# A change to a kernel

A Trainium2 kernel in raw Bass. Each change is traced through the code before it is run; then its result is given, and at the end why.

## The inputs

From the reference program:

~~~python
D_MODEL = 1024
BATCH = 1
SEQ = 4096
DEPTH = 1
DEC_BATCH = 8
DEC_SEQ = 8
PAST_LEN = 2048
PAGE_SIZE = 128
D_MIX = D_MODEL
D_LRU = 3 * D_MODEL // 8
LRU_BLOCKS = 6
LRU_BLOCK = D_LRU // LRU_BLOCKS
CONV_W = 4
RG_C = 8.0
D_SSM = D_MODEL // 4
SSM_GROUP = 16
SSM_GROUPS = D_SSM // SSM_GROUP
SSM_STATE = 64
D_ATT = D_MIX - D_LRU - D_SSM
HEAD_DIM = 64
N_HEADS = D_ATT // HEAD_DIM
DILATED = ((128, 1), (512, 4), (2048, 16))
WINDOW_MAX = 2048
D_IN = 2 * D_LRU + 2 * D_SSM + 4 * D_ATT
SPLITS = (D_LRU, 2 * D_LRU, 2 * D_LRU + D_SSM, 2 * D_LRU + 2 * D_SSM,
          2 * D_LRU + 2 * D_SSM + D_ATT, 2 * D_LRU + 2 * D_SSM + 2 * D_ATT,
          2 * D_LRU + 2 * D_SSM + 3 * D_ATT)
EPS = 1e-6
NEG_INF = -1e30
kernel_name = 'hymba_style_rglru_s5_dilated_decoder_step'
~~~

The reference program's inputs, by name, type and shape:

~~~text
x_prompt: float32 [1, 4096, 1024]
x_sample: float32 [8, 8, 1024]
state_conv: float32 [1, 8, 3, 384]
state_lru: float32 [1, 8, 384]
state_ssm_re: float32 [1, 8, 16, 64]
state_ssm_im: float32 [1, 8, 16, 64]
cache_k: float32 [1, 8, 2048, 6, 64]
cache_v: float32 [1, 8, 2048, 6, 64]
norm_g: float32 [1, 1024]
w_in: float32 [1, 1024, 2816]
conv_w: float32 [1, 4, 384]
conv_b: float32 [1, 384]
w_r: float32 [1, 6, 64, 64]
b_r: float32 [1, 384]
w_i: float32 [1, 6, 64, 64]
b_i: float32 [1, 384]
lru_lambda: float32 [1, 384]
ssm_lambda_re: float32 [1, 16, 64]
ssm_lambda_im: float32 [1, 16, 64]
ssm_log_dt: float32 [1, 16, 64]
ssm_b_re: float32 [1, 16, 64, 16]
ssm_b_im: float32 [1, 16, 64, 16]
ssm_c_re: float32 [1, 16, 16, 64]
ssm_c_im: float32 [1, 16, 16, 64]
ssm_d: float32 [1, 256]
glu_w: float32 [1, 256, 256]
glu_b: float32 [1, 256]
q_norm_g: float32 [1, 64]
k_norm_g: float32 [1, 64]
out_norm_g: float32 [1, 1024]
w_out: float32 [1, 1024, 1024]
~~~

## The kernel

This version passes the check below. Parts that the changes do not touch are left out, as marked.

~~~python
from contextlib import ExitStack
import numpy as np
import concourse.bass as bass
from concourse import mybir
F32 = mybir.dt.float32
F32R = mybir.dt.float32r
ALU = mybir.AluOpType
ACT = mybir.ActivationFunctionType
AX = mybir.AxisListType
ds = bass.ds
P = 128
D = 1024
# ... lines 13 to 15 left out
SMP = NS * TS
# ... lines 17 to 31 left out
def peeled(eng, n, body, lead=1, tail=1):
    for i in range(lead):
        body(i, i == 0, False)
    with eng.Fori(lead, n - tail, 1) as i:
        body(i, False, False)
    for i in range(n - tail, n):
        body(i, False, i == n - 1)
def hold(eng, keep, sem, value):
    if not isinstance(value, int):
# ... lines 41 to 57 left out
TB = 256
NB = SEQ // TB
SUB = TB // P
def project_attention(nc, top, t, keep):
    with ExitStack() as ctx:
# ... lines 63 to 70 left out
        x_tok = f.sb("x_tok", [P, SUB, D])
        sq_sum = f.sb("sq_sum", [P, 2, SUB])
        rs = f.sb("rs_a", [P, 2, SUB])
# ... lines 74 to 98 left out
        def _(sp):
# ... lines 100 to 114 left out
            def stores(blk, first):
                for s in range(SUB):
                    tile = blk * SUB + s
                    store(tile, s, ds(tile * P, P), P)
                    if not (first and s == 0):
                        store_turned(tile - 1, (s + 1) % 2, ds((tile - 1) * P, P), P)
            def body(i, first, last):
                for j in range(2):
# ... lines 123 to 125 left out
                    sp.dma_start(x_raw[:, j], t["xT_p"][:, :, ds((2 * i + j) * TB, TB)]).then_inc(x_loaded[j], 16)
                    if not (first and j == 0):
                        hold(sp, keep, squared, SUB * (2 * i + j))
                    src = t["x_p"].rearrange("(n p) d -> p n d", p=P)
                    sp.dma_start(x_tok[:], src[:, ds((2 * i + j) * SUB, SUB)]).then_inc(tok_loaded, 16)
# ... lines 131 to 135 left out
            hold(sp, keep, squared, SUB * NB)
            sp.dma_start(x_tok[0:SMP, 0], t["x_s"]).then_inc(tok_loaded, 16)
            stores(NB - 1, False)
            store(NT, 0, slice(SEQ, SEQ + SMP), SMP)
            store_turned(NT - 1, 1, slice(SEQ - P, SEQ), P)
            store_turned(NT, 0, slice(SEQ, SEQ + SMP), SMP)
# ... lines 142 to 151 left out
        def _(pe):
            def products(tile, j, s, rows, free_count):
# ... lines 154 to 156 left out
                for c in range(3):
                    for k in range(KT):
# ... lines 159 to 161 left out
                        cols = slice(c * 512, c * 512 + 512)
# ... lines 163 to 175 left out
            def body(i, first, last):
                for j in range(2):
                    pe.wait_ge(x_split, 2 * i + j + 1)
                    for s in range(SUB):
                        tile = (2 * i + j) * SUB + s
                        early = first and j == 0
                        products(tile, j, s, P, None if early else tile - 1)
                        if not (early and s == 0):
                            turn(tile - 1, (s + 1) % 2, P, None if (early and s == 1) else tile - 1)
# ... lines 185 to 190 left out
        def _(act):
# ... lines 192 to 194 left out
            def split(nth, j, n):
                act.wait_ge(x_loaded[j], (nth + 1) * 16)
                act.activation(x_hi[:, j, :, 0:n], x_raw[:, j, :, 0:n], ACT.Copy).then_inc(x_hi_done, 1)
            def squares(blk, j, tiles, rows):
                act.wait_ge(tok_loaded, (blk + 1) * 16)
                for s in range(tiles):
                    act.activation(x_tok[0:rows, s], x_tok[0:rows, s], ACT.Square,
                                   accum_out=sq_sum[0:rows, j, s:s + 1]).then_inc(squared, 1)
# ... lines 203 to 214 left out
            def body(i, first, last):
                for j in range(2):
                    blk = 2 * i + j
                    early = first and j == 0
                    squares(blk, j, SUB, P)
                    sqrt_rs(blk, j, P, SUB)
                    act.wait_ge(rs_ready, blk + 1)
                    for s in range(SUB):
                        tile = blk * SUB + s
                        if not early:
                            act.wait_ge(vg_stored[s], 32 * blk)
                            act.wait_ge(qk_normed, tile - 1)
                        if s == 0:
                            if not early:
                                act.wait_ge(z_done, blk * SUB)
                            split(i + j, (j + 1) % 2, SMP if last and j else TB)
                        copy_out(tile, j, s, P)
                        qk_sqrt(tile, s, P)
            split(0, 0, TB)
            peeled(act, NB // 2, body)
            squares(NB, 0, 1, SMP)
# ... lines 236 to 242 left out
        def _(v):
# ... lines 244 to 253 left out
            def inv_rms(blk, j, rows, tiles, col):
                v.wait_ge(squared, blk * SUB + tiles)
# ... lines 256 to 289 left out
            def body(i, first, last):
                for j in range(2):
                    blk = 2 * i + j
                    early = first and j == 0
                    inv_rms(blk, j, P, SUB, ds(blk * SUB, SUB))
                    for s in range(SUB):
                        tile = blk * SUB + s
                        if s == 0:
                            if not early:
                                v.wait_ge(z_done, blk * SUB)
                            lows(blk + 1, (j + 1) % 2, SMP if last and j else TB)
                        qk_norm(tile, s, P, None if early else blk)
                        if not (early and s == 0):
                            turned_copy(tile - 1, (s + 1) % 2, P, None if early or (first and s == 0) else blk - 1 + s)
            lows(0, 0, TB)
            peeled(v, NB // 2, body)
            inv_rms(NB, 0, SMP, 1, slice(NT, NT + 1))
# ... lines 307 to 309 left out
def project_recurrent(nc, top, t, keep):
    with ExitStack() as ctx:
# ... lines 312 to 319 left out
        rs_wide = f.sb("rs_wide", [P, SUB, P])
# ... lines 321 to 330 left out
        ug = f.sb("ug", [P, SUB, 2 * D_SSM])
# ... lines 332 to 341 left out
        tok_ps = f.ps("tok_ps", [P, SUB, 512])
# ... lines 343 to 349 left out
        rs_spread, rs_turned, rs_copied = f.sem("rs_spread"), f.sem("rs_turned"), f.sem("rs_copied")
        ch_done, xa_out, ga_out = f.sem("ch_done"), f.sem("xa_out"), f.sem("ga_out")
        tok_done, tok_out = f.sem("tok_done"), f.sem("tok_out")
        ug_stored = [f.sem(f"ug_stored{j}") for j in range(SUB)]
# ... lines 354 to 356 left out
        ss_done, ss_root, y_done = f.sem("ss_done"), f.sem("ss_root"), f.sem("ya_done")
# ... lines 358 to 367 left out
        def _(sp):
# ... lines 369 to 384 left out
            def load(nth, j, at):
                if not (isinstance(nth, int) and nth == 0):
                    hold(sp, keep, x_split, 2 * nth + j - 1)
                sp.dma_start(x_raw4[:, j], t["xT_p"][:, :, ds(at, TB)]).then_inc(x_loaded[j], 16)
            def store_tokens(blk, s, at, rows):
                hold(sp, keep, tok_out, SUB * blk + s + 1)
# ... lines 391 to 397 left out
            def body(i, first, last):
                for j in range(2):
# ... lines 400 to 403 left out
                        sp.wait_ge(x_split, NB - 1)
                        sp.dma_start(x_raw4[:, 0, :, 0:SMP], t["xT_s"]).then_inc(x_loaded[0], 16)
                    for s in range(SUB):
                        store_tokens(b, s, ds(b * TB + s * P, P), P)
                    if not first:
                        store_y(b - 2, j, ds((b - 2) * TB, TB), TB)
            peeled(sp, NB // 2, body, 2)
            store_tokens(NB, 0, slice(SEQ, SEQ + SMP), SMP)
            store_y(NB - 2, 0, ds((NB - 2) * TB, TB), TB)
            store_y(NB - 1, 1, ds((NB - 1) * TB, TB), TB)
            sp.dma_start(t["conv_p"], xa[:, 1, :, TB:]).then_inc(state_out, 16)
            sp.dma_start(t["lru_p"], carry[:]).then_inc(state_out, 16)
            store_y(NB, 0, slice(SEQ, SEQ + SMP), SMP)
            sp.wait_ge(samp2, 5)
            sp.dma_start(t["lru_s"], h_s[:]).then_inc(state_out, 16)
            for c in range(LT):
                sp.dma_start(t["conv_s"][:, c], xs[:, c, :, TS:]).then_inc(state_out, 16)
            sp.wait_ge(state_out, 48 + 16 * LT)
            sp.wait_ge(ug_stored[0], 16 * (NB + 1))
            sp.wait_ge(ug_stored[1], 16 * NB)
            sp.wait_ge(y_stored[0], 16 * (NB // 2 + 1))
            sp.wait_ge(y_stored[1], 16 * (NB // 2))
        @block.gpsimd
        def _(pool):
            nc.gpsimd.memset(wg[:], 0.0).then_inc(setup, 1)
            nc.gpsimd.memset(ones[:], 1.0).then_inc(setup, 1)
            nc.gpsimd.memset(eps[:], EPS).then_inc(setup, 1)
            def scale(b, nth, j, n):
                pool.wait_ge(x_loaded[j], 16 * (nth + 1))
                pool.wait_ge(rs_copied, b + 1)
                for k in range(KT):
                    last = nc.gpsimd.tensor_tensor(x_raw4[:, j, k, 0:n], x_raw4[:, j, k, 0:n], rs_row[:, j, 0:n], ALU.mult)
                last.then_inc(x_scaled, 1)
            scale(0, 0, 0, TB)
            def body(i, first, last):
                for j in range(2):
                    b = 2 * i + j
                    scale(b + 1, i + j, (j + 1) % 2, SMP if last and j else TB)
            peeled(pool, NB // 2, body, 2)
        @block.tensor
        def _(pe):
            def spread_rows(b, j, n):
                pe.wait_ge(rs_spread, b + 1)
                for s in range(-(-n // P)):
                    rows = min(P, n - s * P)
                    last = pe.matmul(row_ps[:, s * P:s * P + rows], rs_wide[0:rows, s, :],
                                     keep["ident"][0:rows, 0:rows], start=(s == 0), stop=True, skip_group_check=True)
                last.then_inc(rs_turned, 1)
            def channels(b, j, c, n):
                for k in range(KT):
                    out = ch_ps[:, c % LT, 0:n]
                    cols = slice(c * P, c * P + P)
                    pe.matmul(out, w_hi[:, k, cols], x_hi[:, j, k, 0:n], start=(k == 0), stop=False)
                    pe.matmul(out, w_hi[:, k, cols], x_lo[:, j, k, 0:n], start=False, stop=False)
                    last = pe.matmul(out, w_lo[:, k, cols], x_hi[:, j, k, 0:n], start=False, stop=(k == KT - 1))
                last.then_inc(ch_done, 1)
            def tokens(j, s, rows):
                for k in range(KT):
                    xh = x_hi[:, j, k, s * P:s * P + rows]
                    out = tok_ps[0:rows, s]
                    cols = slice(2 * D_LRU, D_R)
                    pe.matmul(out, xh, w_hi[:, k, cols], start=(k == 0), stop=False)
                    pe.matmul(out, xh, w_lo[:, k, cols], start=False, stop=False)
                    last = pe.matmul(out, x_lo[:, j, k, s * P:s * P + rows], w_hi[:, k, cols], start=False, stop=(k == KT - 1))
                last.then_inc(tok_done, 1)
            def gates(b, j, n):
                for c in range(LT):
                    pe.wait_ge(conv_done, LT * b + c + 1)
                    if not (isinstance(b, int) and b == 0 and c < 2):
                        pe.wait_ge(gates_out, LT * b + max(c - 1, 0))
                    for m in range(2):
                        last = pe.matmul(gate_ps[:, c % 2, m * TB:m * TB + n],
                                         wg[:, m, c], xc[:, j, c, 0:n], start=True, stop=True)
                    last.then_inc(gates_done, 1)
            def sum_squares(b, j, n):
                pe.wait_ge(squared, LT * (b + 1))
                for c in range(LT):
                    last = pe.matmul(row_ps[:, TB:TB + n], ones[:], sg[:, j, c, 0:n], start=(c == 0), stop=(c == LT - 1))
                last.then_inc(ss_done, 1)
            pe.wait_ge(setup, 3)
# ... lines 484 to 500 stand in the diff
                    pe.wait_ge(xa_out, LT * b + c + 1)
                    channels(b, j, LT + c, n)
                for s in range(-(-n // P)):
# ... lines 504 to 520 stand in the diff
        @block.scalar
        def _(act):
            for k in range(KT):
                act.wait_ge(w_scaled, k + 1)
                act.activation(w_hi[:, k], x_raw[:, k % 2, 0:D_R], ACT.Copy).then_inc(w_hi_done, 1)
            act.wait_ge(ini, 16 * 16)
            act.activation(lam[:, 0], vec[:, 3], ACT.Abs).then_inc(setup_act, 1)
            act.wait_ge(setup_act, 1)
            act.activation(lam[:, 0], lam[:, 0], ACT.Exp, scale=-1.0).then_inc(setup_act, 1)
            act.wait_ge(setup_act, 2)
            act.activation(lam[:, 0], lam[:, 0], ACT.Ln, bias=1.0).then_inc(setup_act, 1)
            act.wait_ge(setup_act, 4)
            def copy_rows(b, j, n):
                act.wait_ge(rs_turned, b + 1)
                act.activation(rs_row[:, j, 0:n], row_ps[:, 0:n], ACT.Copy).then_inc(rs_copied, 1)
            def split(b, j, n):
                act.wait_ge(x_scaled, b + 1)
                act.activation(x_hi[:, j, :, 0:n], x_raw4[:, j, :, 0:n], ACT.Copy).then_inc(x_hi_done, 1)
            def gate_functions(b, j, n):
                for c in range(LT):
                    act.wait_ge(gates_done, LT * b + c + 1)
                    if not (isinstance(b, int) and b == 0):
                        act.wait_ge(lru, lru_count(b - 1, L_SCAN, c))
                    act.activation(r[:, c, 0:n], gate_ps[:, c % 2, 0:n], ACT.Sigmoid, bias=vec[:, 1, c:c + 1]).then_inc(samp, 1)
                    act.activation(ig[:, c, 0:n], gate_ps[:, c % 2, TB:TB + n], ACT.Sigmoid, bias=vec[:, 2, c:c + 1]).then_inc(gates_out, 1)
                for c in range(LT):
                    act.wait_ge(samp, LT * b + c + 1)
                    act.activation(r[:, c, 0:n], r[:, c, 0:n], ACT.Tanh, scale=lam[:, 1, c:c + 1]).then_inc(tanh_done, 1)
            def roots(b, j, n):
                for c in range(LT):
                    act.wait_ge(lru, lru_count(b, L_ADD, c))
                    act.activation(r[:, c, 0:n], r[:, c, 0:n], ACT.Sqrt).then_inc(root_done, 1)
            def squares(b, j, n):
                for c in range(LT):
                    act.wait_ge(lru, lru_count(b, L_Y, c))
                    act.activation(sg[:, j, c, 0:n], g[:, j, c, 0:n], ACT.Square).then_inc(squared, 1)
            def norm_root(b, n):
                act.wait_ge(ss_done, b + 1)
                if not (isinstance(b, int) and b == 0):
                    act.wait_ge(y_done, LT * b)
                act.activation(inv[:, 0:n], row_ps[:, TB:TB + n], ACT.Sqrt, scale=1.0 / D_LRU, bias=eps[:]).then_inc(ss_root, 1)
# ... lines 562 to 571 stand in the diff
                        act.wait_ge(conv_done, LT * (b - 1) + 1)
# ... lines 573 to 580 stand in the diff
                        act.wait_ge(y_done, LT * (b - 2) + c + 1)
                    act.activation(g[:, j, c, 0:n], ch_ps[:, c, 0:n], ACT.Copy).then_inc(ga_out, 1)
                for c in range(LT):
                    act.wait_ge(ga_out, LT * b + c + 1)
# ... lines 585 to 594 stand in the diff
                    rows = min(P, n)
                    act.wait_ge(tok_done, SUB * b + s + 1)
# ... lines 597 to 609 stand in the diff
            squares(NB, 0, SMP)
            norm_root(NB, SMP)
        @block.vector
        def _(v):
            v.wait_ge(gain_loaded, 16)
            for k in range(KT):
                v.wait_ge(w_loaded[k % 2], 16 * (k // 2 + 1))
                stage = x_raw[:, k % 2, 0:D_R]
                v.tensor_scalar(stage, stage, gain[:, k:k + 1], None, ALU.mult).then_inc(w_scaled, 1)
                v.wait_ge(w_hi_done, k + 1)
                v.tensor_tensor(w_lo[:, k], stage, w_hi[:, k].bitcast(F32), ALU.subtract).then_inc(w_split, 1)
            v.wait_ge(ini, 16 * 16)
            v.wait_ge(setup_act, 3)
            v.tensor_scalar(lam[:, 2], vec[:, 3], -1.0, 0.0, ALU.mult, ALU.max).then_inc(conv, 1)
            v.wait_ge(conv, 1)
            v.tensor_tensor(lam[:, 2], lam[:, 2], lam[:, 0], ALU.add).then_inc(conv, 1)
            v.wait_ge(conv, 2)
            v.tensor_scalar(lam[:, 1], lam[:, 2], RG_C / 2, None, ALU.mult).then_inc(setup_act, 1)
            v.wait_ge(setup, 3)
            def spread(b, n, cols):
                if not (isinstance(b, int) and b == 0):
                    v.wait_ge(rs_turned, b)
                for s in range(-(-n // P)):
                    rows = min(P, n)
                    last = v.tensor_scalar(rs_wide[0:rows, s], ones[0:rows], keep["rs"][0:rows, cols(s)], None, ALU.mult)
                last.then_inc(rs_spread, 1)
            def lows(b, j, n):
                v.wait_ge(x_hi_done, b + 1)
                v.tensor_tensor(x_lo[:, j, :, 0:n], x_raw4[:, j, :, 0:n], x_hi[:, j, :, 0:n].bitcast(F32),
                                ALU.subtract).then_inc(x_split, 1)
            NCONV = 3 * LT + 1
            def convolve(b, nth, j, is_first, src, out):
                base = NCONV * b + 2
                if src is None:
                    v.wait_ge(xa_out, LT * (b + 1))
                    if is_first:
                        v.memset(xa[:, j, :, 0:CONV_W - 1], 0.0).then_inc(conv, 1)
                    else:
                        v.tensor_copy(xa[:, j, :, 0:CONV_W - 1], xa[:, (j + 1) % 2, :, TB:]).then_inc(conv, 1)
                    v.wait_ge(conv, base + 1)
                    src = lambda c, k: xa[:, j, c, k:k + TB]
                for c in range(LT):
                    v.tensor_scalar(out(c), src(c, 0), cw[:, c, 0:1], vec[:, 0, c:c + 1], ALU.mult, ALU.add).then_inc(conv, 1)
                for k in range(1, CONV_W):
                    for c in range(LT):
                        v.wait_ge(conv, base + 1 + LT * (k - 1) + c + 1)
                        v.scalar_tensor_tensor(out(c), src(c, k), cw[:, c, k:k + 1], out(c), ALU.mult,
                                               ALU.add).then_inc(conv if k < CONV_W - 1 else conv_done, 1)
            def recur(b, j, n, is_first, sample):
                def step(kind, op):
                    for c in range(LT):
                        if kind > 0:
                            v.wait_ge(lru, lru_count(b, kind - 1, c))
                        op(c).then_inc(lru, 1)
                R, Q, I = (lambda c: r[:, c, 0:n]), (lambda c: q[:, c, 0:n]), (lambda c: ig[:, c, 0:n])
                X, G, S = (lambda c: xc[:, j, c, 0:n]), (lambda c: g[:, j, c, 0:n]), (lambda c: sg[:, j, c, 0:n])
                v.wait_ge(tanh_done, LT * (b + 1))
                step(L_ADD, lambda c: v.tensor_scalar(Q(c), R(c), 1.0, None, ALU.add))
                step(L_REC, lambda c: v.reciprocal(Q(c), Q(c)))
                v.wait_ge(root_done, LT * (b + 1))
                step(L_MUL, lambda c: v.scalar_tensor_tensor(R(c), R(c), 2.0, Q(c), ALU.mult, ALU.mult))
                if is_first:
                    v.wait_ge(lru, lru_count(b, L_MUL, LT - 1))
                    v.memset(r[:, :, 0:1], 1.0).then_inc(samp2, 1)
                    v.wait_ge(samp2, 1)
                step(L_A, lambda c: v.tensor_scalar(Q(c), Q(c), 2.0, -1.0, ALU.mult, ALU.add))
                step(L_I, lambda c: v.tensor_tensor(R(c), R(c), I(c), ALU.mult))
                step(L_X, lambda c: v.tensor_tensor(R(c), R(c), X(c), ALU.mult))
                if sample:
                    v.wait_ge(lru, lru_count(b, L_X, LT - 1))
                    a0 = q[:, :, 0:n].rearrange("p c (n k) -> p c n k", k=TS)[:, :, :, 0]
                    x0 = r[:, :, 0:n].rearrange("p c (n k) -> p c n k", k=TS)[:, :, :, 0]
                    v.tensor_tensor(h_s[:], h_s[:], a0, ALU.mult).then_inc(samp2, 1)
                    v.wait_ge(samp2, 2)
                    v.tensor_tensor(x0, x0, h_s[:], ALU.add).then_inc(samp2, 1)
                    v.memset(a0, 0.0).then_inc(samp2, 1)
                    v.wait_ge(samp2, 4)
                if not (is_first or sample):
                    v.wait_ge(carried, b)
                step(L_SCAN, lambda c: v.tensor_tensor_scan(
                    X(c), Q(c), R(c), 0.0 if is_first or sample else carry[:, c:c + 1], ALU.mult, ALU.add))
                if not sample:
                    v.wait_ge(lru, lru_count(b, L_SCAN, LT - 1))
                    v.tensor_copy(carry[:], xc[:, j, :, TB - 1]).then_inc(carried, 1)
                v.wait_ge(silu_sig, LT * (b + 1))
                step(L_G, lambda c: v.tensor_tensor(G(c), G(c), S(c), ALU.mult))
                step(L_Y, lambda c: v.tensor_tensor(G(c), G(c), X(c), ALU.mult))
            def norm(b, nth, j, n):
                v.wait_ge(ss_root, b + 1)
                v.reciprocal(inv[:, 0:n], inv[:, 0:n]).then_inc(inv_done, 1)
                v.wait_ge(inv_done, b + 1)
                if not (isinstance(b, int) and b < 2):
                    v.wait_ge(y_stored[j], 16 * nth)
                for c in range(LT):
# ... lines 704 to 719 stand in the diff
                for j in range(2):
                    main(2 * i + j, i, j, TB, first and j == 0, first and j == 1, first, last)
            peeled(v, NB // 2, body, 2)
            norm(NB - 2, NB // 2 - 1, 0, TB)
            v.tensor_copy(xs[:, :, :, 0:3], conv_s[:]).then_inc(conv, 1)
            v.wait_ge(conv, NCONV * NB + 3)
            v.wait_ge(xa_out, LT * (NB + 1))
            convolve(NB, 0, 0, False, lambda c, k: xs[:, c, :, k:k + TS],
                     lambda c: xc[:, 0, c, 0:SMP].rearrange("p (n k) -> p n k", k=TS))
            recur(NB - 1, 1, TB, False, False)
            norm(NB - 1, NB // 2 - 1, 1, TB)
            recur(NB, 0, SMP, False, True)
            v.tensor_copy(h_s[:], xc[:, 0, :, 0:SMP].rearrange("p c (n k) -> p c n k", k=TS)[:, :, :, TS - 1]).then_inc(samp2, 1)
            norm(NB, NB // 2, 0, SMP)
UNROLL = 4
ROUNDS = SEQ // P // UNROLL
O_ROW = D_ATT + 2 * HEADS
class Tile:
    def __init__(self, level, i, s):
        dil = LEVELS[level][1]
        self.level, self.s, self.dil = level, s, dil
        self.u = ROUNDS * UNROLL * level + UNROLL * i + s
        self.nth = ROUNDS * level + i
        here = isinstance(i, int) and i == 0
        self.half = (here and s == 0, here, s % 2 == 0)[level]
        self.start = (P * UNROLL * i + P * s, P * dil * i + s, 2 * i + s // 2 + P * dil * (s % 2))[level]
def for_tiles(eng, visit):
    before = [None, None]
    for level in range(len(LEVELS)):
        lead = (1, 2, 1)[level]
        def body(i):
            for s in range(UNROLL):
                if s >= 2:
                    back = Tile(level, i, s - 2)
                elif isinstance(i, int) and i == 0:
                    back = before[s]
                else:
                    back = Tile(level, i - 1, s + 2)
                visit(Tile(level, i, s), back)
        for i in range(lead):
            body(i)
        with eng.Fori(lead, ROUNDS, 1) as i:
            body(i)
        before = [Tile(level, ROUNDS - 1, 2), Tile(level, ROUNDS - 1, 3)]
    for tile in before:
        visit(None, tile)
def attend(nc, top, t, keep):
    with ExitStack() as ctx:
        f = Frame(nc, ctx)
        qT = f.sb("qT", [P, PAIRS, SEQ])
        kT = f.sb("kT", [P, PAIRS, SEQ])
        bias = f.sb("bias", [P, len(LEVELS), HEADS, 2 * P])
        q = f.sb("q_tiles", [P, UNROLL, PAIRS, P])
        k = f.sb("k_tiles", [P, UNROLL, PAIRS, 2 * P])
        v = f.sb("v_tiles", [P, UNROLL, 2, D_ATT])
        p = f.sb("p", [P, 2, HEADS, 2 * P])
        pT = f.sb("pT", [P, HEADS, 2, P])
        o = f.sb("o", [P, UNROLL, O_ROW])
        s_ps = f.ps("s_ps", [P, 2, 1024])
        t_ps = f.ps("pT_ps", [P, PAIRS, 512])
        o_ps = f.ps("o_ps", [P, 512])
        qk_loaded = f.sem("qk_loaded")
        v_loaded = [f.sem(f"v_loaded{j}") for j in range(UNROLL)]
        o_stored = [f.sem(f"o_stored{j}") for j in range(UNROLL)]
        qk_copied = f.sem("qk_copied")
        s_done, scored, p_done = f.sem("s_done"), f.sem("scored"), f.sem("p_done")
        p_turned, pT_out, pv_done, o_out = f.sem("p_turned"), f.sem("pT_out"), f.sem("pv_done"), f.sem("o_out")
        block = ctx.enter_context(nc.Block())
        def keys(tile):
            n = P if tile.half else 2 * P
            return ds(tile.start - (0 if tile.half else P * tile.dil), n, step=tile.dil), n
        @block.sync
        def _(sp):
            for h in range(PAIRS):
                sp.dma_start(qT[:, h], t["qkT_all"][:, h, 0:SEQ]).then_inc(qk_loaded, 16)
                sp.dma_start(kT[:, h], t["qkT_all"][:, PAIRS + h, 0:SEQ]).then_inc(qk_loaded, 16)
            sp.dma_start(bias[:], t["bias_p"]).then_inc(qk_loaded, 16)
            def visit(tile, back):
                if tile is not None:
                    if not (isinstance(tile.nth, int) and tile.nth == 0):
                        hold(sp, keep, pv_done, tile.u - UNROLL + 1)
                    own = ds(tile.start, P, step=tile.dil)
                    if tile.half:
                        for c in range(2):
                            cols = slice(c * D_ATT // 2, (c + 1) * D_ATT // 2)
                            sp.dma_start(v[:, tile.s, 1, cols], t["v_all"][own, cols]).then_inc(v_loaded[tile.s], 16)
                    else:
                        prev = ds(tile.start - P * tile.dil, P, step=tile.dil)
                        sp.dma_start(v[:, tile.s, 0], t["v_all"][prev, :]).then_inc(v_loaded[tile.s], 16)
                        sp.dma_start(v[:, tile.s, 1], t["v_all"][own, :]).then_inc(v_loaded[tile.s], 16)
                if back is not None:
                    hold(sp, keep, o_out, back.u + 1)
                    sp.dma_start(t["o_all"][back.level][ds(back.start, P, step=back.dil), :],
# ... lines 813 to 817 left out
        def _(pool):
            pool.wait_ge(qk_loaded, 16 * (2 * PAIRS + 1))
            def visit(tile, back):
                if tile is not None:
                    if not (isinstance(tile.nth, int) and tile.nth == 0):
                        pool.wait_ge(s_done, HEADS * (tile.u - UNROLL + 1))
                    nc.gpsimd.tensor_copy(q[:, tile.s], qT[:, :, ds(tile.start, P, step=tile.dil)])
# ... lines 825 to 828 left out
        def _(pe):
            pe.wait_ge(qk_loaded, 16 * (2 * PAIRS + 1))
            def visit(tile, back):
                if back is not None:
                    pe.wait_ge(p_done, HEADS * (back.u + 1))
                    if not (isinstance(back.u, int) and back.u == 0):
# ... lines 835 to 841 left out
                if tile is not None:
                    _, n = keys(tile)
                    pe.wait_ge(qk_copied, tile.u + 1)
                    for h in range(HEADS):
                        if h in (0, 1, 4, 5) and not (isinstance(tile.u, int) and tile.u == 0):
                            pe.wait_ge(scored, HEADS * (tile.u - 1) + {0: 3, 1: 4, 4: 5, 5: 6}[h])
                        o64 = slice(DH * (h % 2), DH * (h % 2) + DH)
# ... lines 849 to 851 left out
                if back is not None:
                    pe.wait_ge(v_loaded[back.s], 32 * (back.nth + 1))
                    if not (isinstance(back.u, int) and back.u == 0):
# ... lines 855 to 865 left out
        def _(dve):
            def visit(tile, back):
                if back is not None:
                    if not (isinstance(back.u, int) and back.u == 0):
# ... lines 870 to 877 left out
                if tile is not None:
                    _, n = keys(tile)
                    if not (isinstance(tile.nth, int) and tile.nth == 0):
# ... lines 881 to 912 left out
def ssm(nc, top, t, keep):
    with ExitStack() as ctx:
# ... lines 915 to 975 left out
        def _(sp):
# ... lines 977 to 985 left out
            for half, (a, b) in enumerate((("ssm_re_p", "ssm_re_s"), ("ssm_im_p", "ssm_im_s"))):
                at = slice(STATE * half, STATE * half + STATE)
# ... lines 988 to 993 left out
        def _(pool):
# ... lines 995 to 1000 left out
            def body(g, first, last):
# ... lines 1002 to 1005 left out
                nc.gpsimd.tensor_copy(u_g[:], ug[:, 0:KTILES * CH].rearrange("p (a c) e -> p a c e", c=CH)[:, :, :, ds(g * GC, GC)])
                nc.gpsimd.tensor_copy(us_g[:], ugs[:, :, ds(g * GC, GC)])
# ... lines 1008 to 1022 left out
        def _(pe):
            pe.wait_ge(loaded, LOADS)
            pe.matmul(vs_ps[:, 0:GROUPS * NS], turn_i[:], x0[:], start=True, stop=True).then_inc(xi_done, 1)
            def body(g, first, last):
# ... lines 1027 to 1039 left out
                for c in range(CH):
                    at = slice(112 - GC * c, 240 - GC * c)
# ... lines 1042 to 1058 left out
                for a in range(KTILES):
                    at, out = slice(a * P, (a + 1) * P), y_ps[:, a * P:(a + 1) * P]
# ... lines 1061 to 1073 left out
        def _(act):
# ... lines 1075 to 1082 left out
            def body(g, first, last):
# ... lines 1084 to 1094 left out
                act.activation(yb[:, 0:KTILES * CH].rearrange("p (a c) e -> p a c e", c=CH)[:, :, :, ds(g * GC, GC)], y_ps.rearrange("p (a c e) -> p a c e", a=KTILES, c=CH),
                               ACT.Copy).then_inc(y_out, 1)
                act.wait_ge(y_done, 2 * g + 2)
                act.activation(ybs[:, :, ds(g * GC, GC)], ys_ps[0:NS, 0:P].rearrange("p (c e) -> p c e", c=CH),
# ... lines 1099 to 1101 left out
        def _(v):
# ... lines 1103 to 1208 left out
            for c in range(CH):
                n = slice(CH - 1 - c, CH - c)
# ... lines 1211 to 1248 left out
            def body(g, first, last):
                rate = mag[:, CH, ds(g, 1)]
# ... lines 1251 to 1270 left out
                v.scalar_tensor_tensor(dm[:], keep["ident"][:], dcol[:, ds(g, 1)], small_ps[:, 2 * P:3 * P],
# ... lines 1272 to 1274 left out
                v.tensor_copy(h_last[:, :, ds(g, 1)], h[:, :, KC:]).then_inc(last_h, 1)
# ... lines 1276 to 1282 left out
def ssm_gate(nc, f, t, keep, yb, ug, v_ps, small_ps, u_ps):
# ... lines 1284 to 1299 left out
    with nc.Block() as block:
# ... lines 1301 to 1350 left out
        def _(act):
# ... lines 1352 to 1356 left out
            def visit(n, j, rows, first):
# ... lines 1358 to 1370 left out
                act.activation(sq[0:rows], yb[0:rows, n], ACT.Square, accum_out=ss[0:rows, ds(n, 1)]).then_inc(squared, 1)
# ... lines 1372 to 1401 left out
SAMPLE_TILES = [(0, slice(0, 8, 1))] + [(1, slice(c, 8, 4)) for c in range(4)] + [(2, slice(c, c + 1, 1)) for c in range(8)]
NSTEPS = 15
def sample_attend(nc, top, t, keep):
    L = len(LEVELS)
    with ExitStack() as ctx:
# ... lines 1407 to 1440 left out
        def _(sp):
# ... lines 1442 to 1444 left out
            def load_k(n, j, i, first):
                if not first:
                    hold(sp, keep, s_done, n - 1)
                sp.dma_start(k[:, j], t["cache_kT"][ds(n, 1)].rearrange("o p a -> (o p) a")).then_inc(k_loaded[j], 16)
            def load_v(n, j, i, first):
                if not first:
                    hold(sp, keep, pv_done, n - 1)
                sp.dma_start(v[:, j], t["cache_v"][ds(n, 1)].rearrange("o p a -> (o p) a")).then_inc(v_loaded[j], 16)
# ... lines 1453 to 1458 left out
        def _(pool):
            pool.wait_ge(loaded, 48)
            def copy_q(n, j, i, first):
                if not (first and j == 0):
                    pool.wait_ge(s_done, n)
                nc.gpsimd.tensor_copy(q_n[:], qk[:, 0:PAIRS, ds(n * TS, TS)]).then_inc(q_copied, 1)
# ... lines 1465 to 1473 left out
        def _(pe):
            pe.wait_ge(loaded, 48)
            for h in range(HEADS):
                x, at = h // 2, slice(DH * (h % 2), DH * (h % 2) + DH)
                m = pe.matmul(n_ps[at, x * SMP:(x + 1) * SMP], qk[at, x], qk[at, PAIRS + x], start=True, stop=True)
            m.then_inc(n_done, 1)
            def scores(n, j, i, first):
# ... lines 1481 to 1484 left out
                for a, (level, steps) in enumerate(SAMPLE_TILES):
                    for h in range(HEADS):
                        x, at = h // 2, slice(DH * (h % 2), DH * (h % 2) + DH)
# ... lines 1488 to 1509 left out
            def weighted(n, j, i, first):
# ... lines 1511 to 1514 left out
                for h in range(HEADS):
                    x, at = h // 2, slice(DH * (h % 2), DH * (h % 2) + DH)
# ... lines 1517 to 1522 left out
            for h in range(HEADS):
                x, at = h // 2, slice(DH * (h % 2), DH * (h % 2) + DH)
# ... lines 1525 to 1587 left out
def project_out(nc, top, t, keep):
# ... lines 1589 to 1591 left out
    with ExitStack() as ctx:
# ... lines 1593 to 1625 left out
        turned, hi_done, split, projected, added = f.sem("y_turned"), f.sem("y_hi_done"), f.sem("y_split"), f.sem("projected"), f.sem("added")
        block = ctx.enter_context(nc.Block())
        NSTEP = 10
        def height(n):
            if not isinstance(n, int) or n < nt:
                return P
            return SMP if n == nt else 0
        def tokens(n):
            return slice(SEQ, SEQ + SMP) if height(n) == SMP else ds(n * P, P)
        def steps(eng, visit, tail=1):
# ... lines 1636 to 1638 left out
            peeled(eng, nt // 2, body, tail=tail)
            visit(nt, 0, nt // 2)
        def early(n, until):
            return isinstance(n, int) and n < until
        @block.sync
        def _(sp):
            def load_o(n, j):
                if not height(n):
                    return
                if not early(n, 2):
                    hold(sp, keep, normed, n - 1)
                if height(n) == SMP:
                    sp.wait_ge(split, nt - 1)
# ... lines 1652 to 1655 left out
            def load_ab(n, j):
                if not height(n):
                    return
                if not early(n, 2):
                    hold(sp, keep, split, n - 1)
                sp.dma_start(ya[:, j, :, 0:height(n)], t["yaT_all"][:, :, tokens(n)]).then_inc(ab_loaded[j], 16)
                sp.dma_start(yb[0:height(n), j], t["yb_all"][tokens(n), :]).then_inc(ab_loaded[j], 16)
            def load_x(n, j):
                if not height(n):
                    return
                if not early(n, 2):
                    hold(sp, keep, added, n - 1)
                sp.dma_start(x[0:height(n), j], t["x_s"] if height(n) == SMP else t["x_p"][ds(n * P, P), :]).then_inc(x_loaded[j], 16)
# ... lines 1669 to 1680 left out
            def visit(n, j, nth):
# ... lines 1682 to 1685 left out
                sp.dma_start(t["y_s"] if height(n) == SMP else t["y_p"][ds(n * P, P), :],
                             y_out[0:height(n), j]).then_inc(y_stored[j], 16)
            steps(sp, visit, tail=2)
# ... lines 1689 to 1707 left out
        def _(pe):
            def turn(n, j, nth):
# ... lines 1710 to 1712 left out
                if not early(n, 2):
                    pe.wait_ge(split, n - 1)
# ... lines 1715 to 1718 left out
            def project(n, j, half):
                rows = height(n)
                for k in range(KT):
                    out, cols = out_ps[0:rows, j, half], slice(half * 512, half * 512 + 512)
# ... lines 1723 to 1729 left out
            def visit(n, j, nth):
                pe.wait_ge(split, n + 1)
                if not early(n, 2):
# ... lines 1733 to 1739 left out
        def _(act):
            def start_gate(n, j, nth):
                act.wait_ge(o_loaded[j], 32 * (nth + 1))
                if not early(n, 1):
# ... lines 1744 to 1750 left out
            def mean_square(n, j):
                rows = height(n)
                act.wait_ge(gated, n + 1)
                if not early(n, 1):
# ... lines 1755 to 1759 left out
            def highs(n, j, nth):
                rows = height(n)
                act.wait_ge(ab_loaded[j], 32 * (nth + 1))
                if not early(n, 2):
# ... lines 1764 to 1786 left out
        def _(v):
# ... lines 1788 to 1835 left out
            def lows(n, j):
# ... lines 1837 to 1840 left out
                v.tensor_tensor(y_lo[:, j, LT:, 0:rows], t_ps[:, j, 0:TC * P].rearrange("p (c t) -> p c t", c=TC)[:, :, 0:rows],
                                y_hi[:, j, LT:, 0:rows].bitcast(F32), ALU.subtract).then_inc(split, 1)
            def add(n, j, half):
                cols = slice(half * 512, half * 512 + 512)
# ... lines 1845 to 1850 left out
            def visit(n, j, nth):
# ... lines 1852 to 1856 left out
                if not early(n, 2):
# ... lines 1858 to 2000 left out
~~~

## The check

Each version is built for the chip and then run in the instruction-level simulator with its race detector on. The run must end, and the outputs must be finite and agree with the reference within bounds. A version can fail by a data race, a semaphore race, a deadlock, NaN or inf, wrong values, a read of memory that it has not written, or a refusal by the build. The simulator fills memory that was never written with NaN and refuses most reads of bytes that still belong to an earlier tile. The race detector takes semaphore waits and drains, with what follows from them, as order. Queue order serves between TensorE's matmuls and transposes, except in the row-tile case below; on another engine it does not order a compute instruction's write after an earlier compute instruction's read, whatever the distance. It also counts as data races, when nothing orders them, two engines on one PSUM bank and 32-partition quadrant, reads included; two matmuls from different row tiles of one tiling mode into one bank and quadrant; and two Pool instructions in which different Q7 cores both read or both write the same 16 partitions, the cores being counted from each operand's start partition. A wait on an engine's compute instruction covers its earlier compute instructions. Most reads of SBUF or PSUM bytes last written under another tensor's name are refused, padding included.

## Change 1, to the kernel above

~~~diff
--- before.py
+++ after.py
@@ -484,17 +484,20 @@
             pe.wait_ge(ini, 16 * 16)
             spread_rows(0, 0, TB)
             def main(b, j, n, first, last, is_first_block, tail):
+                early = isinstance(b, int)
                 pe.wait_ge(x_split, b + 1)
                 for c in range(LT):
                     if not is_first_block:
                         pe.wait_ge(ga_out, LT * (b - 1) + c + 1)
                     channels(b, j, c, n)
-                if not tail:
-                    if not is_first_block:
-                        if not (isinstance(b, int) and b == 1):
-                            pe.wait_ge(ss_root, b - 1)
-                    pe.wait_ge(rs_copied, b + 1)
-                    spread_rows(b + 1, (j + 1) % 2, SMP if (last and j) else TB)
+                    if c == 0 and not tail:
+                        if not (early and b < 3):
+                            pe.wait_ge(ss_root, b - 2)
+                        pe.wait_ge(rs_copied, b + 1)
+                        spread_rows(b + 1, (j + 1) % 2, SMP if (last and j) else TB)
+                if not (early and b < 2):
+                    pe.wait_ge(rs_copied, min(b + 2, NB + 1) if early else b + 2)
+                    sum_squares(b - 2, j, TB)
                 if not is_first_block:
                     gates(b - 1, (j + 1) % 2, TB)
                 for c in range(LT):
@@ -504,17 +507,13 @@
                     if not is_first_block:
                         pe.wait_ge(tok_out, SUB * (b - 1) + s + 1)
                     tokens(j, s, min(P, n))
-                if not is_first_block:
-                    if not tail:
-                        pe.wait_ge(rs_copied, b + 2)
-                    else:
-                        pe.wait_ge(ss_root, b - 1)
-                    sum_squares(b - 1, (j + 1) % 2, TB)
             def body(i, first, last):
                 for j in range(2):
                     main(2 * i + j, j, TB, first, last, first and j == 0, False)
             peeled(pe, NB // 2, body, 2)
             main(NB, 0, SMP, False, True, False, True)
+            pe.wait_ge(ss_root, NB - 1)
+            sum_squares(NB - 1, 1, TB)
             gates(NB, 0, SMP)
             pe.wait_ge(ss_root, NB)
             sum_squares(NB, 0, SMP)
@@ -562,10 +561,6 @@
             copy_rows(0, 0, TB)
             split(0, 0, TB)
             def main(b, nth, j, n, is_first, second, last, tail):
-                if not (is_first or second):
-                    norm_root(b - 2, TB)
-                if not tail:
-                    copy_rows(b + 1, (j + 1) % 2, SMP if last and j else TB)
                 for c in range(LT):
                     act.wait_ge(ch_done, 2 * LT * b + c + 1)
                     if not (is_first or second):
@@ -573,8 +568,17 @@
                     dst = xs[:, c, :, 3:] if tail else xa[:, j, c, CONV_W - 1:]
                     src = ch_ps[:, c, 0:n]
                     act.activation(dst, src.rearrange("p (n k) -> p n k", k=TS) if tail else src, ACT.Copy).then_inc(xa_out, 1)
+                    if c == 0 and not tail:
+                        copy_rows(b + 1, (j + 1) % 2, SMP if last and j else TB)
+                if not (is_first or second):
+                    squares(b - 2, j, TB)
+                    norm_root(b - 2, TB)
                 if not is_first:
                     gate_functions(b - 1, (j + 1) % 2, TB)
+                if not tail:
+                    if not is_first:
+                        act.wait_ge(tok_done, SUB * b)
+                    split(b + 1, (j + 1) % 2, SMP if last and j else TB)
                 for c in range(LT):
                     act.wait_ge(ch_done, 2 * LT * b + LT + c + 1)
                     if not (is_first or second):
@@ -585,10 +589,6 @@
                     if not (is_first or second):
                         act.wait_ge(ss_done, b - 1)
                     act.activation(sg[:, j, c, 0:n], g[:, j, c, 0:n], ACT.Sigmoid).then_inc(silu_sig, 1)
-                if not tail:
-                    if not is_first:
-                        act.wait_ge(tok_done, SUB * b)
-                    split(b + 1, (j + 1) % 2, SMP if last and j else TB)
                 if not is_first:
                     roots(b - 1, (j + 1) % 2, TB)
                 for s in range(-(-n // P)):
@@ -597,13 +597,12 @@
                     if not is_first:
                         act.wait_ge(ug_stored[s], 16 * b)
                     act.activation(ug[0:rows, s], tok_ps[0:rows, s], ACT.Copy).then_inc(tok_out, 1)
-                if not is_first:
-                    squares(b - 1, (j + 1) % 2, TB)
             def body(i, first, last):
                 for j in range(2):
                     main(2 * i + j, i, j, TB, first and j == 0, first and j == 1, last, False)
             peeled(act, NB // 2, body, 2)
             main(NB, NB // 2, 0, SMP, False, False, True, True)
+            squares(NB - 1, 1, TB)
             norm_root(NB - 1, TB)
             gate_functions(NB, 0, SMP)
             roots(NB, 0, SMP)
@@ -704,16 +703,18 @@
                     v.scalar_tensor_tensor(y[:, j, c, 0:n], g[:, j, c, 0:n], vec[:, 4, c:c + 1], inv[:, 0:n],
                                            ALU.mult, ALU.mult).then_inc(y_done, 1)
             spread(0, TB, lambda s: slice(s, s + 1))
+            spread(1, TB, lambda s: slice(SUB + s, SUB + s + 1))
             lows(0, 0, TB)
             def main(b, nth, j, n, is_first, second, first, last):
                 n1 = SMP if last and j else TB
-                spread(b + 1, n1, lambda s: ds((b + 1) * SUB + s, 1))
                 if not (is_first or second):
                     norm(b - 2, nth - 1, j, TB)
                 convolve(b, nth, j, is_first, None, lambda c: xc[:, j, c])
                 if not is_first:
                     v.wait_ge(tok_done, SUB * b)
                 lows(b + 1, (j + 1) % 2, n1)
+                if not (last and j):
+                    spread(b + 2, SMP if last else TB, lambda s: ds((b + 2) * SUB + s, 1))
                 if not is_first:
                     recur(b - 1, (j + 1) % 2, TB, second, False)
             def body(i, first, last):
~~~

### Trace

1. Hunks in order.
- PE `main`: `spread_rows(b+1)` moves behind channel group c=0, with the `ss_root` wait lowered to b-2; `sum_squares` becomes block b-2 and moves before `gates`. Bank `row_ps`; semaphores `rs_copied`, `ss_root`, `squared`.
- PE end of `main`: the old `sum_squares(b-1)` and its waits go, the tail's `ss_root` b-1 included. `ss_root` NB-1 and `sum_squares(NB-1, 1)` are added before `gates(NB)`.
- ACT `main`: `copy_rows(b+1)` moves behind the first `xa` copy, `squares(b-2)` and `norm_root(b-2)` follow the `xa` loop, and `split(b+1)` moves ahead of the `g` copies.
- ACT end: old `squares(b-1)` goes; `squares(NB-1, 1)` comes after the tail.
- DVE: `spread(1)` in the preamble, then `spread(b+2)` after `lows(b+1)`, skipped at b=15. Buffer `rs_wide`, column of `keep["rs"]`.

2. Counts. NB=16, SUB=2, LT=3. `spread` runs for 0, 1, then b+2 for b=0..14, so 0..16: 17 times. `spread_rows` runs for 0 and b+1 for b=0..15: 17. `copy_rows` likewise: 17. `sum_squares` and `squares` run for b-2 at b=2..16 (0..14), then 15 and 16: 17 each. `norm_root` matches. At b=15, `min(17,17)`=17; at b=16, `min(18,17)`=17. Both are reachable. In the Fori, b starts at 4, `early` is False, and no wait value is negative.

3. Shapes of the early spread. At b=14, `last` holds and j=0: `spread(16, SMP)` with 64 rows and column `(16)*2`=32. That column was filled by `inv_rms(NB, 0, SMP, 1, slice(NT, NT + 1))`. At b=13 it is block 15 with TB. PE at b=15 reads 64 rows for n=SMP, matching.

4. Can DVE overwrite single-buffered `rs_wide` before PE has read it? `spread(b+2)` executes `v.wait_ge(rs_turned, b+2)`, reached only after `spread_rows(b+1)` finished. `spread(1)` waits for 1, from `spread_rows(0)`. PE reaches that after `setup` and `ini` with only `rs_spread` 1 needed, so the preamble does not lock.

5. `row_ps`, one bank by its use of 2*TB columns (its declaration is left out). Before `spread_rows(b+1)` the latest other-half write is `sum_squares(b-3)`, read by `norm_root(b-3)`, which raises `ss_root` to b-2: exactly the wait. At b=3 it asks 1, at b=4 it asks 2. At b=2 no sum was yet written. The earlier row copy is covered by `rs_copied` b+1. Before `sum_squares(b-2)`, `rs_copied` b+2 means `copy_rows(b+1)` has finished.

6. Tail b=16: no spread, and the old `ss_root` wait is gone. Does `sum_squares(14)` hit the bank while ACT runs `norm_root(13)`? Inside it stands `pe.wait_ge(squared, LT * (b + 1))` = 45. The 45th square is issued in ACT `main(16)`, after `norm_root(13)` of `main(15)`, and a wait on an ACT instruction covers earlier ones. Ordered. `sum_squares(15)` has `ss_root` 15, and `sum_squares(16)` has 16.

7. Accumulation bits. As the Trainium skill page on PSUM states, a `first_mm` matmul clears bits over its whole bank on the quadrants it writes, not the data. `spread_rows` starts with s=0, and s=1 finds clear bits and overwrites. `sum_squares` opens with c=0 and runs its three matmuls with no other `row_ps` matmul between. No open group is broken.

8. Buffer `rs_row` slot (j+1)%2: `copy_rows(b+1)` overwrites what Pool `scale(b-1)` read. ACT had waited `x_scaled` b+1 in `split(b)`, and that Pool increment follows `scale(b-1)`. Closed.

9. Early `split(b+1)` writes the `x_hi` slot of block b-1. PE readers: `act.wait_ge(tok_done, SUB * b)` moved with it. DVE reader `lows(b-1)`: the `ch_done` of block b already waited for follows PE's `x_split` b+1. At b=0 slot 1 is fresh. DVE keeps its own `tok_done` wait before `lows`.

10. Buffer `sg`: `squares(b-2, j)` overwrites the sigmoid; `lru_count(b-2, L_Y, c)` covers the L_G read. The next sigmoid of block b waits `ss_done` b-1, now exactly `sum_squares(b-2)` with the same j. Buffer `g`: its copy waits `y_done` LT*(b-2)+c+1; DVE reached those only after `ss_root` b-1, after the squares read `g`.

11. Does the later square loosen DVE's reuse of `xc`? `convolve(b)` rewrites slot j after `recur(b-2)` read it on the same engine, which queue order does not cover. Before it, `norm(b-2)` waits `ss_root` b-1, behind `squares(b-2)`, behind L_Y of b-2; the carry copy is earlier still. Ordered. For `inv`, `norm_root(b-2)` retains `y_done` LT*(b-2). For `r` and `ig`, `gate_functions(b-1)` retains L_SCAN of b-2.

12. Progress, first trip: `spread_rows(0)`, `copy_rows(0)`, `scale(0)`, `split(0)`, `lows(0)`, channel c=0. PE then has `rs_spread` 2 from the DVE preamble and `rs_copied` 1. ACT takes xa c=0, then `rs_turned` 2. Pool scales block 1, ACT splits it, DVE lows it, then `spread(2)` needs `rs_turned` 2. Moves on.

13. Middle trip b=6. PE c=0, `spread_rows(7)` with `rs_spread` 8 from DVE `main(5)`. ACT copies it; `squares(4)` needs `recur(4)`, at the end of DVE `main(5)`, whose roots and tanh are in ACT `main(5)`. PE sums block 4, ACT raises `ss_root` to 5, DVE runs `norm(4)` and `convolve(6)`. `gate_functions(5)` needs PE `gates(5)` and scan 4, both available. `split(7)` needs Pool and the load. DVE `lows(7)`, `spread(8)`, `recur(5)`; ACT's `g` copies need `y_done` 13 to 15 from `norm(4)`, and `roots(5)` comes after L_ADD. No cycle. The load lines in SP's body are left out; the printed sample load needs only `x_split` 15, and SP's preceding `store_y` waits on norms already done in an earlier trip.

14. End. ACT `main(16)` issues `roots(15)`, DVE finishes `recur(15)`, ACT `squares(15)`, PE `sum_squares(15)`, ACT `norm_root(15)` with `y_done` 45 from `norm(14)`, DVE `norm(15)`. PE `gates(16)` has `conv_done` from `convolve(NB)`, issued before `recur(15)`. ACT then does `gate_functions(16)`. Orders agree.

15. Weighing: counts, slots and parities match, and each removed wait has a substitute. The riskiest new access is `sum_squares(14)` in the tail without an `ss_root` wait; `pe.wait_ge(squared, LT * (b + 1))` orders it after `norm_root(13)`. No fault is found in the printed lines, so the forecast is that the version passes; the remaining doubt lies in the unseen SP load lines.

Verdict before the run: it passes the check (chance of passing: 88 in 100).

### Result

The version passed the check.

## Why change 1 passed

A near version deadlocked:

~~~text
DeadlockException: Deadlock detected!
simulate(): machine quiescent with 14 timeline(s) still parked — deadlock:
  Core 0: PE waits for ACT, ACT waits for PE.
  The program has branches, so an instruction said to be still to come may never run.
  Core 0: PE is stuck at I-4425 (Matmult, kernel.py:475): gates_out (Sem128) is 48 and must be >= 49. ACT I-5179 (Activation, kernel.py:544) would add 1, but comes 5 instructions after I-5174, where ACT is stuck; 2 more instructions would add to it.
[cut]
~~~

From that version to this one:

~~~diff
--- before.py
+++ after.py
@@ -513,7 +513,7 @@
             peeled(pe, NB // 2, body, 2)
             main(NB, 0, SMP, False, True, False, True)
-            gates(NB, 0, SMP)
             pe.wait_ge(ss_root, NB - 1)
             sum_squares(NB - 1, 1, TB)
+            gates(NB, 0, SMP)
             pe.wait_ge(ss_root, NB)
             sum_squares(NB, 0, SMP)
~~~

The easiest place to break was the end of PE's stream. `sum_squares(NB - 1, 1, TB)` left `main` and had to be placed again beside `gates(NB, 0, SMP)`. On ACT the tail order is `squares(NB - 1, 1, TB)`, `norm_root(NB - 1, TB)`, `gate_functions(NB, 0, SMP)`. `norm_root` for block 15 waits for `ss_done` 16, which only that sum brings; after block 14 it stands at 15.

The near version put `gates(NB, 0, SMP)` first. For c = 2, `pe.wait_ge(gates_out, LT * b + max(c - 1, 0))` asks 3 * 16 + 1 = 49, while blocks 0 to 15 have given 48, the value in the message. The missing increments come from `gate_functions` of block 16, behind `norm_root` of block 15. ACT's parked I-5174 is likely at that `ss_done` wait; the message does not print its condition. The sum that would free it stood behind the blocked gates.

Here the sum precedes the gates and needs only `ss_root` 15 and `squared` 48, neither of which depends on block 16's gates. The deciding rule comes from the code's waits and the message: on in-order streams, nothing that ACT needs before its block 16 gate functions may stand behind PE's c = 2 gates.

The trace in hindsight. The forecast was right. Step 14 decided it: it puts `sum_squares(15)` and `norm_root(15)` before ACT's `gate_functions(16)`, which is the order the near version violated. It did not work out the wait for `gates_out` 49, and step 15 named the tail's `sum_squares(14)` bank access as riskiest instead; that access is ordered by `squared` 45.

Step 13 rested partly on SP load lines that are left out, and step 5 took `row_ps` as one bank without its declaration. The pass settles for the simulator the doubt over the unseen loads; it does not settle the chip.

To carry over. When a reduction is delayed by a block and its last call is re-placed after the loop, compare the tail order on both engines: a producer must not stand behind an instruction whose wait is met only after the consumer's wait for that producer.
